# A change to a kernel

A Trainium2 kernel in raw Bass. Each change is traced through the code before it is run; then its result is given, and at the end why.

## The inputs

From the reference program:

~~~python
D_MODEL = 1024
BATCH = 1
SEQ = 1024
DEPTH = 1
DEC_BATCH = 8
DEC_SEQ = 4
PAST_LEN = 8192
PAGE_SIZE = 128
MIX_WIDTH = D_MODEL
POOL_WIDTH = MIX_WIDTH // 2
CONV_WIDTH = MIX_WIDTH - POOL_WIDTH
POOL_WINDOWS = (2, 4, 8, 16)
N_POOL_GROUPS = len(POOL_WINDOWS)
POOL_GROUP = POOL_WIDTH // N_POOL_GROUPS
POOL_STATE = max(POOL_WINDOWS) - 1
CONV_KERNEL = 31
CONV_STATE = CONV_KERNEL - 1
N_IN = POOL_WIDTH + 2 * CONV_WIDTH
PEER_HEADS = 8
PEER_KEY_DIM = 256
PEER_HALF = PEER_KEY_DIM // 2
N_KEYS = 128
N_EXPERTS = N_KEYS * N_KEYS
PEER_TOPK = 16
PEER_BLOCK = 128
N_MOD = 6
EPS = 1e-6
kernel_name = 'hybrid_pool_conformer_peer_adaln_step'
_drawn_inputs = setup_inputs
def setup_inputs(seed: int = 0) -> dict:
    key = jax.random.key(seed)
    ks = jax.random.split(key, 24)
    f32 = jnp.float32
    nrm = lambda k, shp, s: (jax.random.normal(k, shp, f32) * s).astype(f32)
    D = D_MODEL
    return {
        'x_prompt': nrm(ks[0], (BATCH, SEQ, D), 1.0),
        'x_sample': nrm(ks[1], (DEC_BATCH, DEC_SEQ, D), 1.0),
        'state_pool': nrm(ks[2], (DEPTH, DEC_BATCH, POOL_STATE, POOL_WIDTH), 1.0),
        'state_conv': nrm(ks[3], (DEPTH, DEC_BATCH, CONV_STATE, CONV_WIDTH), 0.5),
        'c_prompt': nrm(ks[4], (BATCH, D), 1.0),
        'c_sample': nrm(ks[5], (DEC_BATCH, D), 1.0),
        'w_ada': nrm(ks[6], (DEPTH, D, N_MOD * D), 0.5 * D ** -0.5),
        'b_ada': nrm(ks[7], (DEPTH, N_MOD * D), 0.02),
        'g_norm1': 1.0 + nrm(ks[8], (DEPTH, D), 0.05),
        'g_norm2': 1.0 + nrm(ks[9], (DEPTH, D), 0.05),
        'w_in': nrm(ks[10], (DEPTH, D, N_IN), D ** -0.5),
        'b_in': nrm(ks[11], (DEPTH, N_IN), 0.02),
        'w_pool': nrm(ks[12], (DEPTH, N_POOL_GROUPS, POOL_GROUP, POOL_GROUP), POOL_GROUP ** -0.5),
        'pool_scale': 1.0 + nrm(ks[13], (DEPTH, POOL_WIDTH), 0.1),
        'conv_w': nrm(ks[14], (DEPTH, CONV_KERNEL, 1, CONV_WIDTH), CONV_KERNEL ** -0.5),
        'conv_b': nrm(ks[15], (DEPTH, CONV_WIDTH), 0.02),
        'ln_g': 1.0 + nrm(ks[16], (DEPTH, CONV_WIDTH), 0.05),
        'ln_b': nrm(ks[17], (DEPTH, CONV_WIDTH), 0.02),
        'w_out': nrm(ks[18], (DEPTH, MIX_WIDTH, D), MIX_WIDTH ** -0.5),
        'b_out': nrm(ks[19], (DEPTH, D), 0.02),
        'w_query': nrm(ks[20], (DEPTH, D, PEER_HEADS * PEER_KEY_DIM), D ** -0.5),
        'sub_keys': nrm(ks[21], (DEPTH, PEER_HEADS, 2, N_KEYS, PEER_HALF), PEER_HALF ** -0.5),
        'u_table': nrm(ks[22], (DEPTH, N_EXPERTS, D), D ** -0.5),
        'v_table': nrm(ks[23], (DEPTH, N_EXPERTS, D), PEER_HEADS ** -0.5),
        'g_final': 1.0 + nrm(jax.random.fold_in(key, 99), (D,), 0.05),
    }
def setup_inputs(seed=0):
    import zlib
    import numpy as np
    out = dict(_drawn_inputs(seed))
    spreads = {}
    factors = {'g_norm2': 4.178,
     'b_in': 2.816,
     'pool_scale': 2.735,
     'conv_b': 8.0,
     'ln_g': 6.482,
     'ln_b': 21.447,
     'b_out': 6.887}
    for name, (base, spread) in spreads.items():
        noise = np.random.default_rng([zlib.crc32(name.encode()), seed]).standard_normal(out[name].shape)
        drawn = base * np.exp(spread * noise) if base else spread * noise
        out[name] = __import__('jax').numpy.asarray(drawn.astype(out[name].dtype))
    for name, factor in factors.items():
        out[name] = (out[name] * factor).astype(out[name].dtype)
    return out
~~~

## The kernel

This version passes the check below. Parts that the changes do not touch are left out, as marked.

~~~python
from contextlib import ExitStack
import concourse.bass as bass
from concourse import mybir
F32 = mybir.dt.float32
U32 = mybir.dt.uint32
ALU = mybir.AluOpType
ACT = mybir.ActivationFunctionType
AX = mybir.AxisListType.X
P = 128
D = 1024
KC = D // P
T = 1024
NB = T // P
NS = 8
TS = 4
S = NS * TS
NT = T + S
NR = 1 + NS
G = 4
WIN = [2, 4, 8, 16]
PS = 15
CK = 31
CS = CK - 1
# ... lines 24 to 28 left out
HALF = 512
CH = 4
NCH = P // CH
NSG = S // 4
PARTS = 4
PK = H * K // PARTS
PIECES = 6
NU = 6
NV = 6
RING = 3
LAST = NB - 1
SB = NB
GROUPS = [[0, 1], [2, 3, 4], [5, 6, 7, SB]]
# ... lines 42 to 46 left out
MAXN = MAXP + S
W_IN, W_OUT, W_Q = (2, 1, 0), (0, 1), (0, 1, 2, 3)
HK = KC // 2
def group_tiles(g):
    out = [("in", g, m, h) for m in range(3) for h in range(2)]
    out += [("out", g, n, i, h) for n in range(len(PASSES[g])) for i in range(2) for h in range(2)]
    return out + [("q", g, q, h) for q in range(PARTS) for h in range(2)]
HEAD = [t for t in group_tiles(0) if t[0] == "in"]
TAIL = [t for t in group_tiles(0) if t[0] != "in"]
TILES = [("ada", n, h) for n in range(4) for h in range(2)] + HEAD + [("ada", n, h) for n in range(4, 10) for h in range(2)]
TILES += [t for t in TAIL if t[0] == "out" or t[2] == 0] + [("ada", n, h) for n in (10, 11) for h in range(2)]
TILES += [t for t in TAIL if t[0] == "q" and t[2]]
FIRST = len(TILES)
# ... lines 60 to 66 stand in the diff
Q_NO = {t: i for i, t in enumerate(t for t in TILES if t[0] == "q")}
def rows(b):
    return P if b < NB else S
SCORES = [(part, b) for bs in GROUPS for part in range(PARTS) for b in bs]
# ... lines 71 to 73 left out
TOPS = [(part, b) for b in range(NB + 1) for part in range(PARTS)]
TOP_NO = {x: i for i, x in enumerate(TOPS)}
def query_steps(g):
    out = []
    for part in range(PARTS):
# ... lines 79 to 84 left out
def top_steps(todo):
    out = []
    for i, x in enumerate(todo):
        was = todo[i - 1:i]
        out += [("top", *x, 0)] + [("exp", *w) for w in was] + [("top", *x, 1), ("top", *x, 2)] + [("nrm", *w) for w in was]
        out += [("turn", w[1]) for w in was if w[0] == PARTS - 1] + [("top", *x, i) for i in range(3, PIECES)]
    return out + [("gap", 1), ("exp", *todo[-1]), ("gap", 1), ("nrm", *todo[-1]), ("turn", todo[-1][1])]
def mixer_steps(g):
    bs = GROUPS[g]
    out = [("state",), ("gap", 1)] if SB in bs else []
# ... lines 95 to 97 left out
    out += [("gap", 2)] if SB in bs else []
# ... lines 99 to 102 left out
    for n, bl in enumerate(PASSES[g]):
# ... lines 104 to 110 left out
        if SB in bl:
            out += [("gap", 4), ("norm", SB), ("gap", 2), ("turn2", SB)]
# ... lines 113 to 115 left out
def lay_out():
    slots = [[] for _ in range((NB + 1) * NCH)]
    load = [0] * len(slots)
# ... lines 119 to 123 left out
    def fill(items, at, room):
        last = at
        for i in items:
            if i[0] == "gap":
                at = max(at, last + i[1])
                continue
            while load[at] >= (room if at >= NCH else 8):
                at += 1
            slots[at].append(i)
            load[at] += cost(i)
            last = at
            if i[0] == "s":
                scored[i[1:]] = at
        return at
    def spread(items, s0, s1):
        n = sum(1 for i in items if i[0] == "top")
        at, last = float(s0), s0
        for i in items:
            if i[0] == "gap":
                at = max(at, last + i[1])
                continue
            if i[0] == "top" and i[3] == 0 and i[1:3] in scored:
                at = max(at, scored[i[1:3]] + 4)
            last = int(at)
            slots[last].append(i)
# ... lines 149 to 165 stand in the diff
          u_table, v_table, g_final, y_prompt, y_sample, pool_prompt, conv_prompt, pool_sample, conv_sample):
    x1_dram = nc.dram_tensor("x1_scratch", [NT, D], F32, kind="Internal").ap()
    h2_dram = nc.dram_tensor("h2_scratch", [NB + 1, P, D], F32, kind="Internal").ap()
    s_dram = nc.dram_tensor("score_scratch", [NB + 1, PARTS, P, 4 * NKEY], F32, kind="Internal").ap()
    mod_dram = nc.dram_tensor("mod_scratch", [12, P, P], F32, kind="Internal").ap()
    with ExitStack() as ctx:
        def sb(name, shape, dt=F32):
            return ctx.enter_context(nc.sbuf_tensor(name, shape, dt))
        def sem(name):
            return ctx.enter_context(nc.semaphore(name))
        ps = [ctx.enter_context(nc.psum_tensor(f"bank{i}", [P, HALF], F32)) for i in range(8)]
# ... lines 177 to 193 left out
        gt1 = sb("gt1", [P, D])
        mod2 = sb("mod2", [P, 3, D])
        S2, A2, GT2 = range(3)
        gfin = sb("gfin", [P, D])
        wring = sb("wring", [P, 2, HK, HALF])
# ... lines 199 to 201 left out
        bout = hbuf[0:1, KC * MAXN - D:KC * MAXN]
# ... lines 203 to 218 left out
        xr = sb("xr", [P, 2, D])
        sst = sb("sst", [P, 2, 4])
        nst = sb("nst", [P, 2, 4])
        u_ring = sb("u_ring", [P, NU, D])
        v_ring = sb("v_ring", [P, NV, D])
        h2 = sb("h2", [P, 2, D])
        y = sb("y", [P, D])
        scratch = sb("scratch", [P, D])
# ... lines 227 to 252 left out
        xflat = act_x[:, :, :, :].rearrange("p a j c -> p (a j c)")
        bada = xflat[:, 0:12 * P].rearrange("p (n c) -> p n c", n=12)
        g2q = xflat[:, 12 * P:14 * P].rearrange("p (n c) -> p n c", n=2)
# ... lines 256 to 261 stand in the diff
        diag0 = u_ring[:, :, :].rearrange("p a (b k) -> p (a b) k", k=P)
        csil, prow, cwrow = h2[0:NR, 1, :], h2[0:36, 0, 0:P], h2[0:CK * G, 0, P:2 * P]
        sprow, scrow = xr[0:NS * PS, 1, 0:GW], xr[0:NS * CS // 2, 0, :].rearrange("p (h n) -> p h n", h=2)
        def diag_at(g, c, j):
            d = c * CK + j
            if g == 0:
                d %= 56
                return diag0[:, d] if d < 48 else dring[:, d - 48]
# ... lines 270 to 276 stand in the diff
            if g == 0:
                first = c * CK + q * 4
                last = min(first + 4, (c + 1) * CK) - 1
                if last < DIAGS0:
                    return 0
                return (last - DIAGS0) // CK * NQ + (last - DIAGS0) % CK // 4 + 1
            first = c * CK + q * 4
            last = min(first + 4, (c + 1) * CK) - 1
            if last < 8:
                return batch_no(g, 0, 0)
# ... lines 287 to 299 stand in the diff
        s_in = [sem(f"s_in{i}") for i in range(2)]
        st_stored, y_stored = sem("st_stored"), sem("y_stored")
        const_ready, csil_ready, ct_ps, ct_ready, par_ps, par_ready, key_ps, key_ready, wp_ready = (
            sem(n) for n in ("const_ready", "csil_ready", "ct_ps", "ct_ready", "par_ps", "par_ready", "key_ps", "key_ready", "wp_ready"))
        mod_ps, mod_taken, modt_ps, modt_ready = (sem(n) for n in ("mod_ps", "mod_taken", "modt_ps", "modt_ready"))
        bada_zero, x_zero = sem("bada_zero"), sem("x_zero")
        xss, xstd, xn_ready, xt_ps, xt_taken, xs_ready = (
            sem(n) for n in ("xss", "xstd", "xn_ready", "xt_ps", "xt_taken", "xs_ready"))
        proj_ps, sig_ready, glu_done, hp_ready = (sem(n) for n in ("proj_ps", "sig_ready", "glu_done", "hp_ready"))
        diag_ready, diag_used, conv_taken, box_ready, pool_ps, pool_taken, head_ready = (
            sem(n) for n in ("diag_ready", "diag_used", "conv_taken", "box_ready", "pool_ps", "pool_taken", "head_ready"))
        mean_ps, xc_ready, sq_ready, var_ps, lnstd_ready, yn_ready, cm_ready = (
            sem(n) for n in ("mean_ps", "xc_ready", "sq_ready", "var_ps", "lnstd_ready", "yn_ready", "cm_ready"))
        zs_ps, zs_ready, new_ready, st_ps, st_ready = (sem(n) for n in ("zs_ps", "zs_ready", "new_ready", "st_ps", "st_ready"))
        mix_ps, x1_ready, ss_done, std_done, h2_ready, h2_ps, h2t_ready = (
            sem(n) for n in ("mix_ps", "x1_ready", "ss_done", "std_done", "h2_ready", "h2_ps", "h2t_ready"))
        out_used, q_used, q_ps, qt_ready, s_ps, s_taken, s_used, top_ready, exp_ready, found = (
            sem(n) for n in ("out_used", "q_used", "q_ps", "qt_ready", "s_ps", "s_taken", "s_used", "top_ready", "exp_ready", "found"))
        eidt_ps, eidt_ready, fold_ready = sem("eidt_ps"), sem("eidt_ready"), sem("fold_ready")
        u_free, v_free, gel_ready, act_ready, act_ps, act_taken, x_ready, acc_free, fin_ss, fin_std, y_ready = (
            sem(n) for n in ("u_free", "v_free", "gel_ready", "act_ready", "act_ps", "act_taken", "x_ready", "acc_free", "fin_ss", "fin_std", "y_ready"))
# ... lines 321 to 323 left out
        turned = [sum(1 for s_ in range((p + 1) * NCH) for step in steps[s_] if step[0] == "turn") for p in range(NB + 1)]
        def s_at(part, b):
            return s_sb[:, TOP_NO[part, b] % 2] if b else s0[:, part]
        def norm_tile(b):
            return h2[:, b] if b < 2 else xr_at("x1", b) if b < NB else xr_at("fold", SB)
# ... lines 329 to 331 left out
        def h2_cols(b):
            return h2t[3] if b == SB else h2t[GROUPS[GROUP_OF[b]].index(b)]
# ... lines 334 to 351 left out
        def projected_at(g, m, c):
            return 2 * G * (3 * g + m) + G + c + 1
        XUSE = []
# ... lines 355 to 361 left out
        for s_, todo in enumerate(steps):
            for step in todo:
# ... lines 364 to 374 left out
                elif kind == "norm":
                    transfers[s_ + 2].append(("h2", step[1]))
                    if step[1] == LAST:
                        transfers[s_ + 2].append(("mod2",))
# ... lines 379 to 385 left out
        for s_, todo in enumerate(steps):
            for step in todo:
                if step[0] == "top":
                    part, b, i = step[1:]
                    n = TOP_NO[part, b] + 2
                    if i == 3 and n < len(TOPS) and n >= PARTS + 2:
                        at = max(s_ + 1, spilled[TOPS[n]] + 1)
                        transfers[at].append(("scores", *TOPS[n]))
                        loaded_at[TOPS[n]] = at
                    elif i == 0 and n >= PARTS + 4:
                        assert loaded_at[part, b] < s_, (part, b)
        def tile_source(i):
            t = TILES[i]
            if t[0] == "in":
                w, n = w_in, W_IN[t[2]]
            else:
                w, n = {"ada": w_ada, "out": w_out, "q": w_query}[t[0]], t[-2]
            h = t[-1] * HK * P
            return w[0, h:h + HK * P, n * HALF:(n + 1) * HALF].rearrange("(k p) n -> p k n", p=P)
        def tile_after(*t):
            i = TILE_NO[t]
            return next((j for j in range(i + 1, len(TILES)) if PLACE[j] == PLACE[i]), None)
        V_LAST, U_ALL = LAST * P + CH * (NSG + 2), NB * P + NSG * CH
        def v_place(n):
            if n < V_LAST:
                return v_ring[:, n % NV], v_in[n % NV], n // NV
            k, m = (n - V_LAST) % (NV + NU), (n - V_LAST) // (NV + NU)
# ... lines 413 to 418 stand in the diff
            i = XNO[use]
            eng.wait_ge(xr_in[i % 2], 16 * sum(XDMAS[i % 2:i + 1:2]))
        block = ctx.enter_context(nc.Block())
        @block.sync
        def _(sp):
            def tile(i):
# ... lines 425 to 439 stand in the diff
                    was, a = XUSE[i - 2]
                    if was == "state":
                        sp.wait_ge(zs_ps, 1)
                    elif was == "x":
# ... lines 444 to 450 left out
                if use == "state":
                    if b == 0:
                        sp.dma_start(xr[0:NS * CS // 2, i % 2, :].rearrange("p (h n) -> p h n", h=2),
                                     state_conv[0].rearrange("(h b) s n -> (b s) h n", h=2)).then_inc(xr_in[i % 2], 16)
                    else:
                        sp.dma_start(xr[0:NS * PS, i % 2, 0:GW], state_pool[0].rearrange("b s n -> (b s) n")).then_inc(xr_in[i % 2], 16)
                elif use == "fold":
                    sp.wait_ge(x1_stored[SB % 2], 16 * (SB // 2 + 1))
                    for q in range(4):
                        sp.dma_start(xr[q * S:(q + 1) * S, i % 2], x1_dram[T:NT, :]).then_inc(xr_in[i % 2], 16)
                else:
                    src = x_prompt[0, b * P:(b + 1) * P, :] if b < NB else x_sample.rearrange("b t d -> (b t) d")
                    sp.dma_start(xr[0:rows(b), i % 2], src).then_inc(xr_in[i % 2], 16)
            def bout_load(g):
                sp.wait_ge(proj_ps, projected_at(g, 2, G - 1))
                sp.dma_start(bout, b_out).then_inc(bout_in, 16)
# ... lines 467 to 476 left out
            def h2_load(p):
                sp.wait_ge(h2_stored[p % 2], 16 * (p // 2))
                sp.wait_ge(u_free, P * (p - 1))
                sp.dma_start(h2[:, p % 2], h2_dram[p]).then_inc(h2_in, 16)
# ... lines 481 to 484 left out
            def scores_load(part, b):
                i, n = TOP_NO[part, b], SPILL_NO[part, b]
                sp.wait_ge(s_stored[n % 2], 16 * (n // 2 + 1))
                if i >= PARTS + 2:
                    sp.wait_ge(s_used, i - 1)
                sp.dma_start(s_sb[:, i % 2].rearrange("p a m -> p (a m)"), s_dram[b, part]).then_inc(s_in[i % 2], 16)
            def y_load(b):
                sp.wait_ge(x1_stored[b % 2], 16 * (b // 2 + 1))
                sp.dma_start(y[:, :], x1_dram[b * P:(b + 1) * P, :]).then_inc(y_in, 16)
            def y_store(b):
                sp.wait_ge(y_ready, b + 1)
                sp.dma_start(y_prompt[0, b * P:(b + 1) * P, :], y[:, :]).then_inc(y_stored, 16)
                sp.wait_ge(y_stored, (b + 1) * 16)
# ... lines 498 to 511 stand in the diff
                    sp.dma_start(pool_prompt[0, 0], st_out[0:PS, 0]).then_inc(st_stored, 16)
                elif s == 1:
                    sp.dma_start(conv_prompt[0, 0], st_out[0:CS, 1]).then_inc(st_stored, 16)
                else:
                    for b in range(NS):
                        if s == 2:
                            sp.dma_start(pool_sample[0, b, PS - TS:PS, :], st_out[b * TS:(b + 1) * TS, 2]).then_inc(st_stored, 16)
                        else:
                            sp.dma_start(conv_sample[0, b, CS - TS:CS, :], st_out[b * TS:(b + 1) * TS, 3]).then_inc(st_stored, 16)
# ... lines 521 to 524 left out
            for j in range(4):
                sp.dma_start(bada[j * S:j * S + NR], b_ada[0].rearrange("(n j c) -> j n c", j=4, c=P)[j].unsqueeze(0).broadcast_to([NR, 12, P])
# ... lines 527 to 530 left out
            for row, n_rows, src in ((0, 12, b_in), (12, 4, conv_b), (16, 4, ln_g), (20, 4, ln_b), (24, 4, pool_scale), (28, 8, g_norm1)):
                sp.dma_start(prow[row:row + n_rows, :], src[0].rearrange("(c p) -> c p", p=P)).then_inc(par_in, 16)
            sp.dma_start(cwrow, conv_w[0, :, 0, :].rearrange("j (c p) -> (j c) p", p=P)).then_inc(par_in, 16)
            tile(3)
            xr_load(1)
# ... lines 536 to 543 stand in the diff
                    sp.dma_start(wpn[:, :, :], w_pool[0].rearrange("g c d -> c g d")).then_inc(wp_in, 16)
                elif i == TILE_NO["in", 0, 1, 0]:
# ... lines 546 to 572 stand in the diff
            for part in range(2):
                scores_load(part, 1)
            sp.dma_start(pool_sample[0, :, 0:PS - TS, :], state_pool[0, :, TS:PS, :]).then_inc(st_stored, 16)
            sp.dma_start(conv_sample[0, :, 0:CS - TS, :], state_conv[0, :, TS:CS, :]).then_inc(st_stored, 16)
            for s, todo in enumerate(transfers):
                for t in todo:
                    if t[0] == "xr":
                        xr_load(t[1])
                    elif t[0] == "bout":
                        bout_load(t[1])
# ... lines 583 to 592 left out
                    elif t[0] == "gt1":
                        sample_gt1()
                    elif t[0] == "mod2":
                        sample_mod2()
                p = s // NCH
                if s % NCH == NCH - 2 and 0 < p < NB:
                    h2_load(p + 1)
                if s % NCH == 3 and p >= 2:
                    y_store(p - 2)
                    y_load(p - 1)
            y_store(LAST)
            for j in range(TS):
                sp.dma_start(y[j * S:j * S + NS, :], x1_dram[T:NT, :].rearrange("(r j) d -> j r d", j=TS)[j]).then_inc(y_in, 16)
                sp.dma_start(mod2[j * S:j * S + NS, GT2].rearrange("p (n j c) -> p n j c", n=2, j=4),
                             mod_dram[10:12].rearrange("n (j q) c -> q n j c", q=S)[1:NR]).then_inc(gt2_in, 16)
            sp.wait_ge(y_ready, NB + 1)
            for j in range(TS):
                sp.dma_start(y_sample[:, j, :], y[j * S:j * S + NS, :]).then_inc(y_stored, 16)
            sp.wait_ge(y_stored, NB * 16 + TS * 16)
            sp.wait_ge(st_stored, 16 * (4 + 2 * NS))
        @block.gpsimd
        def _(pool):
# ... lines 615 to 633 left out
                pool.memset(iota[:, k:k + 1], float(k))
            for q in range(4):
                pool.drain()
# ... lines 637 to 642 stand in the diff
                    if b < NB:
                        pool.wait_ge(found, TOP_NO[k // PK, b] + 1)
                    else:
# ... lines 646 to 649 left out
                pool.indirect_dma_start(u_ring[:, n % NU], None, u_table[0], bass.IndirectOffsetOnAxis(ap=col, axis=0)
                                        ).then_inc(u_in[n % NU], 16)
            def v_fetch(b, i):
# ... lines 653 to 655 left out
                if n == 0:
                    pool.wait_ge(q_ps, 2 * PARTS)
# ... lines 658 to 668 left out
            for p in range(NB + 1):
                for c in range(NCH):
# ... lines 671 to 676 left out
                    if p == 0 and c == NCH // 2:
                        pool.wait_ge(mod_taken, 12)
# ... lines 679 to 683 left out
        def _(act):
            act.wait_ge(c_in, 32)
            act.activation(csil, csil, ACT.Silu).then_inc(csil_ready, 1)
            def diagonals(g, c, q):
                n = batch_freed(g, c, q)
                if n:
                    act.wait_ge(diag_used, n)
                for j in range(4 * q, min(4 * q + 4, CK)):
                    last = act.activation(diag_at(g, c, j), ident[:, :], ACT.Copy, scale=cw[:, j, c:c + 1])
                last.then_inc(diag_ready, 1)
            def x_root(b):
                act.wait_ge(xss, b + 1)
                n = rows(b)
                act.activation(sst[0:n, b % 2, 1:2], sst[0:n, b % 2, 0:1], ACT.Sqrt, bias=eps_c[0:n, :], scale=1.0 / D).then_inc(xstd, 1)
# ... lines 698 to 707 left out
            def projected(g, m, c):
                if m == 1:
                    return
                act.wait_ge(proj_ps, projected_at(g, m, c))
# ... lines 712 to 722 left out
            def convolved(g, c):
                act.wait_ge(diag_used, batch_no(g, c, NQ - 1) + 1)
# ... lines 725 to 748 left out
            def h2_root(b):
                act.wait_ge(ss_done, b + 1)
                act.activation(nst[:, b % 2, 1:2], nst[:, b % 2, 0:1], ACT.Sqrt, bias=eps_c[:, :], scale=1.0 / D).then_inc(std_done, 1)
# ... lines 752 to 790 left out
            def spread(b, i):
                act.wait_ge(act_taken, b + 1)
                if b == 0 and i == 0:
                    act.wait_ge(x_zero, 1)
                n = b * P + S * i
                if n >= 2 * S:
                    act.wait_ge(v_free, n - S)
                if b < NB:
                    src = actt[:, :].rearrange("p (j r) -> p j r", j=4)[:, :, 8 * i:8 * i + 8]
                else:
                    src = actt[:, 0:S].rearrange("p (r j) -> p j r", j=TS)
                spots = act_x[:, i % 2, :, XB:XB + 8 * S].rearrange("p j (r c) -> p j r c", c=S)[:, :, :, 0]
                act.activation(spots, src, ACT.Copy).then_inc(x_ready, 1)
            def fin_root(b):
                act.wait_ge(fin_ss, b + 1)
                act.activation(st[:, 3:4], st[:, 2:3], ACT.Sqrt, bias=eps_c[:, :], scale=1.0 / D).then_inc(fin_std, 1)
            def next_tile(*used):
                i = tile_after(*used)
                if i is not None:
                    act.wait_ge(*tile_used(BEFORE[i]))
                    act.dma_start(places[PLACE[i]], tile_source(i)).then_inc(w_at[PLACE[i]], 16)
            def keys(i):
                act.wait_ge(key_ps, i + 1)
                act.activation(keyt[:, 4 * i:4 * i + 4, :], ps[7 - i % 2][:, :].rearrange("p (a m) -> p a m", a=4), ACT.Copy).then_inc(key_ready, 1)
            x_root(0)
# ... lines 816 to 826 stand in the diff
                    projected(0, m, c)
                    if m == 0:
# ... lines 829 to 835 stand in the diff
                    for c, w in enumerate(WIN):
                        act.activation(wpw[:, c, :], wpn[:, c, :], ACT.Copy, scale=1.0 / w)
                    act.drain()
                    act.activation(wpn[:, :, :], wpn[:, :, :], ACT.Copy, scale=-1.0).then_inc(wp_ready, 1)
            for c in range(PE_CONV):
                while made < len(ahead) and batch_freed(0, *ahead[made]) <= batch_no(0, c, NQ - 1) + 1:
                    diagonals(0, *ahead[made])
                    made += 1
# ... lines 844 to 856 left out
            for part in range(PARTS):
# ... lines 858 to 863 left out
            for p in range(NB + 1):
                for c in range(NCH):
                    if p and c == 0:
                        take_weights(p - 1)
                    if p and c in SPREAD_AT:
                        spread(p - 1, SPREAD_AT.index(c))
# ... lines 870 to 926 left out
        def _(dve):
            def modulation(n):
                dve.wait_ge(mod_ps, 2 * n + 2)
                if n >= 2:
                    if n - 2 < 4:
                        dve.wait_ge(modt_ps, n - 1)
                    else:
                        dve.wait_ge(mod_stored[n % 2], 16 * ((n - 6) // 2 + 1))
                m = modst[:, n % 2]
                last = dve.tensor_tensor(m, ps[n % 2][:, 0:P], bada[:, n], ALU.add)
                if n in (8, 9):
                    dve.drain()
                    last = dve.scalar_tensor_tensor(out=m, in0=m, scalar=1.0, in1=g2q[:, n - 8], op0=ALU.add, op1=ALU.mult)
                last.then_inc(mod_taken, 1)
# ... lines 941 to 956 left out
            def sample_columns():
                t0, n = cols(SB)
                dve.wait_ge(xt_taken, SB + 1)
# ... lines 960 to 963 left out
                dve.tensor_tensor(hs, hs, modt[:, 0, :, 1:NR].unsqueeze(3).broadcast_to(shape), ALU.add).then_inc(xs_ready, 1)
# ... lines 965 to 972 left out
            def glu(g, c):
                np, bank = prompt_cols(g), ps[PROJ[c]]
                dve.wait_ge(proj_ps, projected_at(g, 1, c))
# ... lines 976 to 1016 left out
            def centre(g):
# ... lines 1018 to 1020 left out
                dve.tensor_tensor(m, m, ps[4][:, 0:n].unsqueeze(1).broadcast_to([P, G, n]), ALU.subtract).then_inc(xc_ready, 1)
            def scale(g):
# ... lines 1023 to 1026 left out
                m = mixt[:, G:2 * G, 0:n]
                dve.tensor_tensor(m, m, rs[:, 0:n].unsqueeze(1).broadcast_to([P, G, n]), ALU.mult).then_inc(yn_ready, 1)
            def add_x(b):
# ... lines 1030 to 1036 stand in the diff
                dve.drain()
                dve.tensor_tensor(x, x, scratch[0:n, :], ALU.add).then_inc(x1_ready, 1)
                dve.drain()
                if b < NB:
                    dve.tensor_tensor_reduce(scratch[:, :], x, x, 1.0, 0.0, ALU.mult, ALU.add, nst[:, b % 2, 0:1]).then_inc(ss_done, 1)
                    dve.drain()
            def norm(b):
                x, h = xr_at("x1", b) if b < NB else xr_at("fold", SB), norm_tile(b)
# ... lines 1045 to 1051 stand in the diff
                r = nst[:, b % 2, 2:3]
                dve.reciprocal(r, nst[:, b % 2, 1:2])
                dve.drain()
                dve.scalar_tensor_tensor(out=h, in0=x, scalar=r, in1=mod2[:, A2], op0=ALU.mult, op1=ALU.mult)
                dve.drain()
                dve.tensor_tensor(h, h, mod2[:, S2], ALU.add).then_inc(h2_ready, 1)
                dve.drain()
            def top16(vals, idx, src, rep):
                dve.max(vals[:, 0:8], src)
                dve.drain()
                dve.match_replace(rep, vals[:, 0:8], src, -3.0e38)
                dve.max_index(idx[:, 0:8], vals[:, 0:8], src)
# ... lines 1064 to 1070 left out
            def pair_top(j):
                dve.tensor_tensor(comb.rearrange("p (a b) -> p a b", a=K), sv[:, 2 * j].unsqueeze(2).broadcast_to([P, K, K]),
                                  sv[:, 2 * j + 1].unsqueeze(1).broadcast_to([P, K, K]), ALU.add)
                dve.drain()
                top16(fv[:, j], fpos[:, j], comb, comb_rep)
            def key_numbers(a):
                shape = [P, 2, K, K]
                dve.tensor_tensor(hot[:, :, :, :], fhalff[:, :, a * K:(a + 1) * K].unsqueeze(3).broadcast_to(shape),
                                  iota[:, :].unsqueeze(1).unsqueeze(1).broadcast_to(shape), ALU.is_equal)
                dve.drain()
                dve.tensor_tensor(hot[:, :, :, :], hot[:, :, :, :], sif[:, a:4:2, :].unsqueeze(2).broadcast_to(shape), ALU.mult)
# ... lines 1082 to 1084 left out
            def piece(part, b, i):
# ... lines 1086 to 1088 left out
                if i == 0:
                    if b:
                        dve.wait_ge(s_in[n % 2], 16 * ((n - PARTS) // 2 + 1))
# ... lines 1092 to 1138 left out
            def chunk(b, c):
                if c == 0:
                    if b >= 2:
                        dve.wait_ge(h2_in, 16 * (b - 1))
# ... lines 1143 to 1149 left out
            def weigh(b):
                if b < NB:
                    dve.wait_ge(gel_ready, PARTS * (b + 1))
                    dve.tensor_tensor(act_w[:, :], dot[:, b % 2], gate[:, b % RING].rearrange("p h k -> p (h k)"), ALU.mult)
                else:
                    dve.wait_ge(gel_ready, PARTS * NB + 1)
# ... lines 1156 to 1163 left out
            def finish(b):
                dve.wait_ge(v_free, P * (b + 1) if b < NB else P * NB + S)
                dve.wait_ge(gt2_in, 16 if b < NB else 16 * (1 + TS))
                for i in range(2):
                    dve.tensor_tensor(scratch[:, i * HALF:(i + 1) * HALF], acc[i][:, :], mod2[:, GT2, i * HALF:(i + 1) * HALF], ALU.mult)
                dve.drain().then_inc(acc_free, 1)
                dve.wait_ge(y_in, 16 * (b + 1 if b < NB else NB + TS))
# ... lines 1171 to 1176 left out
                dve.scalar_tensor_tensor(out=y[:, :], in0=y[:, :], scalar=st[:, 5:6], in1=gfin[:, :], op0=ALU.mult, op1=ALU.mult).then_inc(y_ready, 1)
# ... lines 1178 to 1181 left out
            modulation(0)
            norm_x(0)
            modulation(1)
# ... lines 1185 to 1189 left out
            modulation(2)
            modulation(3)
# ... lines 1192 to 1194 left out
            dve.scalar_tensor_tensor(out=modt[:, 1], in0=m[:, KC:2 * KC, 0:NR], scalar=1.0, in1=g1t.unsqueeze(2).broadcast_to([P, KC, NR]),
                                     op0=ALU.add, op1=ALU.mult).then_inc(modt_ready, 1)
            for c in range(G):
# ... lines 1198 to 1211 stand in the diff
                add_x(b)
                norm(b)
            for i in range(PIECES):
                piece(0, 0, i)
            modulation(10)
            modulation(11)
            dve.wait_ge(gfin_in, 16)
            for p in range(NB + 1):
                for c in range(NCH):
                    if p < NB or c < NSG:
                        chunk(p, c)
                    slot = p * NCH + c - DVE_LAG
                    for step in steps[slot] if slot >= 0 else []:
# ... lines 1225 to 1232 left out
                        elif kind == "x" and step[1] == SB:
# ... lines 1234 to 1267 left out
        def _(pe):
            def tile(*t):
                i = TILE_NO[t]
                pe.wait_ge(w_at[PLACE[i]], 16 * (NTH[i] + 1))
                return places[PLACE[i]]
            def modulation(n):
                if n >= 2:
                    pe.wait_ge(mod_taken, n - 1)
                bank = ps[n % 2]
                for h in range(2):
                    w = tile("ada", n, h)
                    for k in range(HK):
                        for j in range(4):
                            last = pe.matmul(bank[j * S:(j + 1) * S, 0:P], ct[:, h * HK + k, :], w[:, k, j * P:(j + 1) * P],
                                             start=(h + k == 0), stop=(h * HK + k == KC - 1))
                    last.then_inc(mod_ps, 1)
            def modulation_turned(n):
                pe.wait_ge(mod_taken, n + 1)
                pe.transpose(ps[6][:, n * P:(n + 1) * P], modst[:, n % 2], ident[:, :]).then_inc(modt_ps, 1)
            def keys_turned(i):
                pe.wait_ge(key_in, 16)
                if i >= 2:
                    pe.wait_ge(key_ready, i - 1)
                for a in range(4):
                    last = pe.transpose(ps[7 - i % 2][:, a * P:(a + 1) * P], krow[:, 4 * i + a, :], ident[:, :])
                last.then_inc(key_ps, 1)
# ... lines 1294 to 1304 left out
            def project(g, m, h, c):
# ... lines 1306 to 1320 left out
                last.then_inc(proj_ps, 1)
            def convolve(g, c, q0, q1):
                np = prompt_cols(g)
                if q0 == 0:
                    pe.wait_ge(glu_done, g * G + c + 1)
                    if c == 0:
                        pe.wait_ge(hp_ready, g * G + G)
                    if SB in GROUPS[g]:
                        pe.wait_ge(conv_taken, g * G + c)
                    elif c >= 2:
                        pe.wait_ge(conv_taken, g * G + c - 1)
                for q in range(q0, q1):
                    pe.wait_ge(diag_ready, batch_no(g, c, q) + 1)
                    for j in range(4 * q, min(4 * q + 4, CK)):
                        last = pe.matmul(ps[2 + c % 2][:, 0:np], diag_at(g, c, j), zc[:, c, j:j + np], start=(j == 0), stop=(j == CK - 1))
                        if SB in GROUPS[g]:
                            last = pe.matmul(ps[7][:, c * S:(c + 1) * S], diag_at(g, c, j), zcs[:, c, :, j:j + TS],
                                             start=(j == 0), stop=(j == CK - 1))
                    last.then_inc(diag_used, 1)
            def pool_out(g, c):
# ... lines 1341 to 1344 left out
                if SB in GROUPS[g]:
# ... lines 1346 to 1352 left out
                if SB in GROUPS[g]:
                    box = (box_bs[:, c - 1] if c % 2 else box_as[:, c])[:, :, BX:BX + TS]
                    pe.matmul(ps[7][:, P + c * S:P + (c + 1) * S], wpn[:, c, :], zps[:, c, :, PS:PS + TS], start=True, stop=False)
# ... lines 1356 to 1370 left out
            def mix(b, p, i, h):
                g = GROUP_OF[b]
                w = tile("out", g, p, i, h)
# ... lines 1374 to 1380 stand in the diff
                bank = ps[pair(b)[i]][0:n, :]
                if h == 0:
                    pe.matmul(bank, ones1[0:1, 0:n], bout[:, i * HALF:(i + 1) * HALF], start=True, stop=False)
# ... lines 1384 to 1427 left out
            def numbers(b, p):
                pe.wait_ge(found, TOP_NO[PARTS - 1, b] + 1)
# ... lines 1430 to 1444 left out
            def states_out(s):
# ... lines 1446 to 1451 left out
                for c in range(G):
                    src = (zp[:, c, t:t + PS], zc[:, c, t:t + CS], new_rows[:, 0, c], new_rows[:, 1, c])[s]
# ... lines 1454 to 1456 left out
            def weights(b):
                pe.wait_ge(act_ready, b + 1)
                pe.wait_ge(eidt_ready, turned[min(b, LAST)])
# ... lines 1460 to 1465 left out
            def tokens(b, c):
# ... lines 1467 to 1471 left out
                n_rows = NCH if b < NB else NSG
                a = XB + 31 * r - 8 * i
                for j0 in (0, 2):
# ... lines 1475 to 1478 left out
                    for h in range(2):
                        for j in (j0, j0 + 1):
                            n = b * P + 4 * c + j
                            last = pe.matmul(acc[h][j * S:(j + 1) * S, :], act_x[:, i % 2, j, a:a + S],
                                             v_place(n)[0][:, h * HALF:(h + 1) * HALF], start=(c == 0), stop=(c == n_rows - 1))
# ... lines 1484 to 1491 left out
            modulation(0)
# ... lines 1493 to 1495 left out
            modulation(1)
            modulation(2)
# ... lines 1498 to 1502 left out
            modulation(3)
            modulation_turned(2)
            modulation_turned(3)
            for m in range(3):
# ... lines 1507 to 1524 stand in the diff
            variance(0)
            for b in GROUPS[0]:
                for i in range(2):
                    for h in range(2):
                        mix(b, 0, i, h)
            for part in range(PARTS):
# ... lines 1531 to 1536 left out
                if part == 0:
                    modulation(10)
                    modulation(11)
            for p in range(NB + 1):
                for c in range(NCH):
# ... lines 1542 to 1545 left out
                    for step in steps[p * NCH + c]:
# ... lines 1547 to 1553 left out
                        elif kind == "conv":
                            convolve(step[1], step[2], 2 * step[3], 2 * step[3] + 2)
# ... lines 1556 to 1596 left out
~~~

## The check

Each version is built for the chip and then run in the instruction-level simulator with its race detector on. The run must end, and the outputs must be finite and agree with the reference within bounds. A version can fail by a data race, a semaphore race, a deadlock, NaN or inf, wrong values, a read of memory that it has not written, or a refusal by the build. The simulator fills memory that was never written with NaN and refuses most reads of bytes that still belong to an earlier tile.

## Change 1, to the kernel above

~~~diff
--- before.py
+++ after.py
@@ -60,7 +60,7 @@
 for g_ in range(1, NG):
     TILES += group_tiles(g_)
 TILE_NO = {t: i for i, t in enumerate(TILES)}
-PLACE = [i % 4 if i < FIRST else (i - FIRST) % 2 for i in range(len(TILES))]
+PLACE = [i if i < 8 else i % 4 if i < FIRST else (i - FIRST) % 2 for i in range(len(TILES))]
 NTH = [sum(1 for j in range(i) if PLACE[j] == PLACE[i]) for i in range(len(TILES))]
 BEFORE = [max([j for j in range(i) if PLACE[j] == PLACE[i]], default=None) for i in range(len(TILES))]
 OUT_NO = {t: i for i, t in enumerate(t for t in TILES if t[0] == "out")}
@@ -149,17 +149,17 @@
             if i[0] == "top":
                 at += max(s1 - at, 1) / n
                 n -= 1
-    at = 2
+    at = 5
     for g in range(1, NG):
         steps = mixer_steps(g) + [("gap", 1)] + query_steps(g)
         if SB in GROUPS[g]:
             steps += [("state_out", s) for s in range(4)]
         at = fill(steps, at, ROOM[g])
-    first = [("exp", 0, 0), ("nrm", 0, 0)] + top_steps([(part, 0) for part in range(1, PARTS)] + [(part, 1) for part in range(PARTS)])
-    spread(first, 0, NCH)
-    for b in range(2, NB):
-        spread(top_steps([(part, b) for part in range(PARTS)]), (b - 1) * NCH + 8, b * NCH + 5)
-    spread(top_steps([(part, SB) for part in range(PARTS)]), LAST * NCH + 6, NB * NCH - 3)
+    spread(top_steps([(part, 0) for part in range(1, PARTS)]), 0, 18)
+    slots[5] += [("exp", 0, 0), ("nrm", 0, 0)]
+    for b in range(1, NB):
+        spread(top_steps([(part, b) for part in range(PARTS)]), 18 + 30 * (b - 1), 18 + 30 * b)
+    spread(top_steps([(part, SB) for part in range(PARTS)]), 18 + 30 * LAST, NB * NCH - 3)
     return slots
 def build(nc, x_prompt, x_sample, state_pool, state_conv, c_prompt, c_sample, w_ada, b_ada, g_norm1, g_norm2,
           w_in, b_in, w_pool, pool_scale, conv_w, conv_b, ln_g, ln_b, w_out, b_out, w_query, sub_keys,
@@ -256,6 +256,7 @@
         more = [v_ring[:, 2 * i:2 * i + 2, :].rearrange("p a (b n) -> p (a b) n", n=HALF) for i in range(2)]
         ct = y[:, 0:KC * S].rearrange("p (k r) -> p k r", k=KC)
         modst = y[:, KC * S:KC * S + 2 * P].rearrange("p (n c) -> p n c", n=2)
+        more += [r[:, a:a + 2, :].rearrange("p a (b n) -> p (a b) n", n=HALF) for r, a in ((u_ring, 0), (u_ring, 2), (u_ring, 4), (v_ring, 4))]
         places = [wring[:, 0], wring[:, 1]] + more
         krow = v_ring[:, 4:6, :].rearrange("p a (b k) -> p (a b) k", k=P)
         s0 = v_ring[:, 4:6, :].rearrange("p a (b c k) -> p (a b) c k", b=2, k=P)
@@ -270,7 +271,7 @@
             return dring[:, d % 8]
         NQ = 8
         DIAGS0 = 56
-        PE_CONV = 2
+        PE_CONV = 1
         def batch_no(g, c, q):
             return (g * G + c - (PE_CONV if g else 0)) * NQ + q
         def batch_freed(g, c, q):
@@ -287,13 +288,15 @@
             return batch_no(g, (last - 8) // CK, (last - 8) % CK // 4) + 1
         c_in, par_in, wp_in, key_in, bada_in, g2_in, gfin_in = (
             sem(n) for n in ("c_in", "par_in", "wp_in", "key_in", "bada_in", "g2_in", "gfin_in"))
-        w_at = [sem(f"w_at{i}") for i in range(4)]
+        w_at = [sem(f"w_at{i}") for i in range(8)]
         xr_in = [sem(f"xr_in{i}") for i in range(2)]
-        bout_in, gt1_in, mod2_in, gt2_in, h2_in, y_in = (
-            sem(n) for n in ("bout_in", "gt1_in", "mod2_in", "gt2_in", "h2_in", "y_in"))
+        bout0_in, gt1_in, mod2_in = (sem(n) for n in ("bout0_in", "gt1_in", "mod2_in"))
+        bout_in, gt1s_in, mod2s_in, gt2_in, h2_in, y_in = (
+            sem(n) for n in ("bout_in", "gt1s_in", "mod2s_in", "gt2_in", "h2_in", "y_in"))
         u_in = [sem(f"u_in{i}") for i in range(NU)]
         v_in = [sem(f"v_in{i}") for i in range(NV)]
         mod_stored = [sem(f"mod_stored{i}") for i in range(2)]
+        mod_last = sem("mod_last")
         x1_stored = [sem(f"x1_stored{i}") for i in range(2)]
         h2_stored = [sem(f"h2_stored{i}") for i in range(2)]
         s_stored = [sem(f"s_stored{i}") for i in range(2)]
@@ -413,6 +416,9 @@
             if k < NV:
                 return v_ring[:, k], v_in[k], V_LAST // NV + m
             return u_ring[:, k - NV], u_in[k - NV], U_ALL // NU + m
+        def mod_row(eng, out, n, r, count, ready):
+            src = mod_dram[2 * n:2 * n + 2].rearrange("n (j q) c -> q n j c", q=S)[r]
+            eng.dma_start(out.rearrange("p (n j c) -> p n j c", n=2, j=4), src.unsqueeze(0).broadcast_to([count, 2, 4, P])).then_inc(ready, 16)
         def xr_at(*use):
             return xr[:, XNO[use] % 2]
         def xr_wait(eng, *use):
@@ -425,15 +431,6 @@
                 if BEFORE[i] is not None:
                     sp.wait_ge(*tile_used(BEFORE[i]))
                 sp.dma_start(places[PLACE[i]], tile_source(i)).then_inc(w_at[PLACE[i]], 16)
-            def mod_store(n):
-                sp.wait_ge(mod_taken, n + 1)
-                sp.dma_start(mod_dram[n], modst[:, n % 2]).then_inc(mod_stored[n % 2], 16)
-            def mod_row(out, n, r, count, ready):
-                src = mod_dram[2 * n:2 * n + 2].rearrange("n (j q) c -> q n j c", q=S)[r]
-                sp.dma_start(out.rearrange("p (n j c) -> p n j c", n=2, j=4), src.unsqueeze(0).broadcast_to([count, 2, 4, P])).then_inc(ready, 16)
-            def mod_wait(n):
-                for i in range(2):
-                    sp.wait_ge(mod_stored[i], 16 * (n - 1))
             def xr_load(i):
                 use, b = XUSE[i]
                 if i >= 2:
@@ -498,14 +495,14 @@
             def sample_gt1():
                 sp.wait_ge(x1_ready, NB)
                 for r in range(NS):
-                    mod_row(gt1[r * TS:(r + 1) * TS, :], 2, 1 + r, TS, gt1_in)
+                    mod_row(sp, gt1[r * TS:(r + 1) * TS, :], 2, 1 + r, TS, gt1s_in)
             def sample_mod2():
                 sp.wait_ge(h2_ready, NB)
                 for q in range(4):
                     for r in range(NS):
                         p0 = q * S + r * TS
                         for a, n in ((S2, 3), (A2, 4)):
-                            mod_row(mod2[p0:p0 + TS, a], n, 1 + r, TS, mod2_in)
+                            mod_row(sp, mod2[p0:p0 + TS, a], n, 1 + r, TS, mod2s_in)
             def state_store(s):
                 sp.wait_ge(st_ready, s + 1)
                 if s == 0:
@@ -536,8 +533,6 @@
             for i in range(4, FIRST + 2):
                 tile(i)
                 was = TILES[i - 4]
-                if was[0] == "ada" and was[1] >= 4 and was[2]:
-                    mod_store(was[1])
                 if was[0] == "q" and was[3]:
                     spill(was[2], 1)
                 if i == TILE_NO["in", 0, 0, 0]:
@@ -546,27 +541,22 @@
                     for j in range(4):
                         sp.dma_start(g2q[j * S:j * S + NR], g_norm2[0].rearrange("(i j c) -> j i c", i=2, j=4)[j].unsqueeze(0).broadcast_to([NR, 2, P])
                                      ).then_inc(g2_in, 16)
+                    sp.wait_ge(mod_ps, 8)
                     sp.dma_start(krow, sub_keys[0].rearrange("h p m k -> m (h p) k")).then_inc(key_in, 16)
-                elif i == TILE_NO["ada", 9, 1]:
-                    mod_wait(2)
-                    mod_row(gt1[:, :], 2, 0, P, gt1_in)
-                elif i == TILE_NO["out", 0, 0, 1, 1]:
-                    bout_load(0)
-                    mod_wait(3)
-                    mod_row(mod2[:, S2], 3, 0, P, mod2_in)
-                elif i == TILE_NO["q", 0, 0, 1]:
-                    mod_wait(4)
-                    mod_row(mod2[:, A2], 4, 0, P, mod2_in)
-                    sp.dma_start(gfin[:, :], g_final.rearrange("(a d) -> a d", a=1).broadcast_to([P, D])).then_inc(gfin_in, 16)
                 elif i == TILE_NO["out", 0, 0, 0, 1]:
                     xr_load(2)
                     xr_load(3)
+                elif i == TILE_NO["q", 0, 0, 1]:
+                    sp.dma_start(gfin[:, :], g_final.rearrange("(a d) -> a d", a=1).broadcast_to([P, D])).then_inc(gfin_in, 16)
                 elif i == TILE_NO["q", 0, 2, 1]:
+                    for n in (10, 11):
+                        sp.wait_ge(mod_taken, n + 1)
+                        sp.dma_start(mod_dram[n], modst[:, n % 2]).then_inc(mod_last, 16)
                     x1_store(0)
                     x1_store(1)
             spill(PARTS - 1, 1)
-            mod_wait(5)
-            mod_row(mod2[:, GT2], 5, 0, P, gt2_in)
+            sp.wait_ge(mod_last, 16 * 2)
+            mod_row(sp, mod2[:, GT2], 5, 0, P, gt2_in)
             xr_load(4)
             xr_load(5)
             y_load(0)
@@ -637,6 +627,16 @@
                 pool.affine_select(out=sel[:, :], in_=sel[:, :], compare_op=ALU.not_equal, fill=1.0, base=-q * S,
                                    pattern=[[-1, S]], channel_multiplier=1)
             pool.drain().then_inc(const_ready, 1)
+            pool.wait_ge(proj_ps, projected_at(0, 2, G - 1))
+            pool.dma_start(bout, b_out).then_inc(bout0_in, 16)
+            for n in range(4, 10):
+                pool.wait_ge(mod_taken, n + 1)
+                pool.dma_start(mod_dram[n], modst[:, n % 2]).then_inc(mod_stored[n % 2], 16)
+                if n % 2:
+                    for i in range(2):
+                        pool.wait_ge(mod_stored[i], 16 * (n // 2 - 1))
+                    out, ready = {5: (gt1[:, :], gt1_in), 7: (mod2[:, S2], mod2_in), 9: (mod2[:, A2], mod2_in)}[n]
+                    mod_row(pool, out, n // 2, 0, P, ready)
             def u_fetch(b, k):
                 n = b * P + k
                 if k % PK == 0:
@@ -816,11 +816,11 @@
             x_root(1)
             act.wait_ge(par_ready, 1)
             ahead = [(c, q) for c in range(PE_CONV) for q in range(NQ)]
-            for c, q in ahead[:2]:
-                diagonals(0, c, q)
             act.wait_ge(modt_ready, 1)
             for b in GROUPS[0]:
                 x_columns(b)
+            for c, q in ahead[:2]:
+                diagonals(0, c, q)
             made = 2
             for m in (0, 2):
                 for c in range(G):
@@ -829,7 +829,7 @@
                         diagonals(0, *ahead[made])
                         made += 1
                 if m == 0:
-                    while batch_freed(0, *ahead[made]) == 0:
+                    while made < len(ahead) and batch_freed(0, *ahead[made]) == 0:
                         diagonals(0, *ahead[made])
                         made += 1
                     act.wait_ge(wp_in, 16)
@@ -1030,7 +1030,10 @@
                 n = rows(b)
                 x = xr_at("x1", b)[0:n]
                 dve.wait_ge(mix_ps, b + 1)
-                dve.wait_ge(gt1_in, 16 if b < NB else 16 * (1 + NS))
+                if b < NB:
+                    dve.wait_ge(gt1_in, 16)
+                else:
+                    dve.wait_ge(gt1s_in, 16 * NS)
                 xr_wait(dve, "x1", b)
                 for h in range(2):
                     dve.tensor_tensor(scratch[0:n, h * HALF:(h + 1) * HALF], ps[pair(b)[h]][0:n, :], gt1[0:n, h * HALF:(h + 1) * HALF], ALU.mult)
@@ -1045,7 +1048,10 @@
                 if b == SB:
                     xr_wait(dve, "fold", SB)
                     dve.tensor_tensor_reduce(scratch[:, :], x, x, 1.0, 0.0, ALU.mult, ALU.add, nst[:, b % 2, 0:1]).then_inc(ss_done, 1)
-                dve.wait_ge(mod2_in, 16 * (2 if b < NB else 2 + 4 * NS * 2))
+                if b < NB:
+                    dve.wait_ge(mod2_in, 16 * 2)
+                else:
+                    dve.wait_ge(mod2s_in, 16 * 4 * NS * 2)
                 if 2 <= b < NB:
                     dve.wait_ge(x1_stored[b % 2], 16 * (b // 2 + 1))
                 dve.wait_ge(std_done, b + 1)
@@ -1198,14 +1204,10 @@
                 glu(0, c)
             dve.drain()
             taps(PE_CONV, G)
-            modulation(4)
-            modulation(5)
             boxes(0)
-            modulation(6)
-            modulation(7)
             dve.wait_ge(g2_in, 16 * 4)
-            modulation(8)
-            modulation(9)
+            for n in range(4, 10):
+                modulation(n)
             centre(0)
             scale(0)
             for b in GROUPS[0]:
@@ -1374,7 +1376,10 @@
                 t0, n = cols(b)
                 first = i == 0 and h == 0
                 if first and b == GROUPS[g][0]:
-                    pe.wait_ge(bout_in, 16 * (g + 1))
+                    if g:
+                        pe.wait_ge(bout_in, 16 * g)
+                    else:
+                        pe.wait_ge(bout0_in, 16)
                     pe.wait_ge(cm_ready, g + 1)
                 if first and p:
                     pe.wait_ge(h2t_ready, b - 1)
@@ -1507,18 +1512,14 @@
                 for h in range(2):
                     for c in range(G):
                         project(0, m, h, c)
-            convolve(0, 0, 0, NQ)
-            modulation(4)
-            modulation(5)
-            convolve(0, 1, 0, NQ)
-            modulation(6)
-            modulation(7)
+            for c in range(PE_CONV):
+                convolve(0, c, 0, NQ)
+            keys_turned(0)
+            keys_turned(1)
+            for n in range(4, 10):
+                modulation(n)
             for c in range(G):
                 pool_out(0, c)
-            modulation(8)
-            modulation(9)
-            keys_turned(0)
-            keys_turned(1)
             mean(0)
             keys_turned(2)
             keys_turned(3)
~~~

### Trace

1. Hunks in order.
- `PLACE`: tiles 0–7 get places 0–7; later tiles before `FIRST` keep `i % 4`. `NTH` and `BEFORE` follow.
- `lay_out`: `at = 5`, new spread ranges, `("exp", 0, 0), ("nrm", 0, 0)` appended to slot 5.
- `more +=`: places 4, 5, 6 are `u_ring[:, 0:2]`, `[2:4]`, `[4:6]`; place 7 is `v_ring[:, 4:6]`.
- `PE_CONV` goes from 2 to 1.
- Semaphores: eight `w_at`, plus `bout0_in`, `gt1s_in`, `mod2s_in`, `mod_last`.
- `mod_row` takes an engine; `mod_store` and `mod_wait` are removed.
- Sample rows count on `gt1s_in` and `mod2s_in`.
- SP loop: `mod_ps >= 8` before the `krow` load; stores 10 and 11 on `mod_last`; the `gt1`, `mod2` and `bout_load(0)` loads leave.
- Pool: `bout` load, stores 4–9, three `mod_row` loads.
- ACT: the first two diagonal batches move after `x_columns`; the `while` gets a bound.
- DVE: split waits, and modulations 4–9 run after `boxes(0)`.
- PE: `bout0_in` wait; order is convolve, keys 0 and 1, modulations 4–9, `pool_out`.

2. Places. Tiles 0–7 are `("ada", n, h)` for n < 4, at index 2n+h. HEAD is 8–13 and ada 4..9 are 14–25. Places 4–7 each hold one tile: ada(2,0), ada(2,1), ada(3,0), ada(3,1). Each view is [P, 4, 512], which matches `wring[:, i]` with HK = 4. Tile 8 has place 0, `BEFORE` 0 and `NTH` 1, so PE waits for 32 on `w_at[0]`. Tile 12 has `BEFORE` 8 and `NTH` 2, so it waits for 48. The counts are consistent.

3. Place 7 against `krow` (both `v_ring[:, 4:6]`). `modulation(n)` increments `mod_ps` once per h, so modulation 3 ends at 8. `sp.wait_ge(mod_ps, 8)` precedes the `krow` DMA, and PE read tile 7 only after `w_at[7]`. This orders both the write-after-write and the write-after-read. PE reaches modulation 3 using only tiles 0–7 and loads issued earlier, while the wait sits at i = 10, so no cycle forms.

4. Places 4–6 against `diag0 = u_ring`. For g = 0, c = 0, j runs 0..30 and d < 48. `diag0[:, d]` is row d//8 of `u_ring`, so rows 0–3, which are places 4 and 5. These are read by `modulation(2)`. Do the ACT writes follow those reads? The diagonals now come after `act.wait_ge(modt_ready, 1)`. `modt_ready` is incremented by the DVE op after `modulation(2)` and `modulation(3)`, and DVE `modulation(3)` waits `mod_ps >= 8`. If lines 1192–1194 also increment `modt_ready`, they still follow that wait. Closed by `dve.wait_ge(mod_ps, 2 * n + 2)`. The first `u_fetch` waits on `found`, far later.

5. `PE_CONV = 1` on ACT. `ahead` has 8 batches and `made` starts at 2. The m = 0 loop adds up to 4, giving 6. With last ≤ 30 < 56, `batch_freed` is 0, so the `while` makes batches 6 and 7 and stops at `made < len(ahead)`. Line 828 shows `if m == 0`, so m = 2 makes none. `batch_no(1, 0, 0)` = (4−1)·8 = 24 under the formula as printed. Group 0 increments `diag_used` only 8 times. With the old value, (4−2)·8 = 16 matched two convolutions of 8 batches. With PE_CONV = 1 the formula must give 8 for (1,0,0), but it gives (4 − 1)·8 = 24. The true offset removes the channels not done on PE, G − PE_CONV. With G = 4, that equals PE_CONV only when PE_CONV = 2.

6. Following the mismatch. `def batch_no(g, c, q): return (g * G + c - (PE_CONV if g else 0)) * NQ + q` is printed unchanged in the diff. In group 0, PE runs `for c in range(PE_CONV): convolve(0, c, 0, NQ)`, which gives `diag_used` = 8. ACT makes `ahead`, which gives `diag_ready` = 8. DVE handles the other channels with `taps(PE_CONV, G)`.
- Group 1, c = 0, q = 0, on ACT: first = 0, last = 3 < 8, so `batch_freed` returns `batch_no(1, 0, 0)` = 24. `diagonals` then does `act.wait_ge(diag_used, 24)`.
- In the passing version this is 16, exactly the count left by group 0. Now only 8 exist.
- `diag_used` grows only in `convolve`, and there PE first waits `diag_ready >= batch_no(1, 0, 0) + 1` = 25. `diag_ready` stands at 8 and grows only in `diagonals`.
- On these lines, ACT's wait for 24 needs PE, and PE's wait for 25 needs ACT. Even at the end of the kernel neither count could move from 8.
The step lists for groups 1 and 2 are partly left out. The printed `kind == "conv"` line passes `step[1]` as g, so group 1 convolves on PE. This hang holds on every schedule that reaches group 1.

7. Can something fail earlier? Consider the modulation chain. PE `modulation(n)` waits `mod_taken >= n−1`. DVE `modulation(6)` waits `mod_stored[0] >= 16`, which is store 4; n = 9 waits `mod_stored[1] >= 32`, which is store 7; n = 10 waits `mod_stored[0] >= 48`, which is store 8; n = 11 waits 48 on index 1, which is store 9. Pool issues 4, 6, 8 and 5, 7, 9, so each semaphore reaches 48. Store 6 is issued after the Pool waited for 16 on both semaphores at n = 5, so no two DMAs share a semaphore unordered. Pool first waits `proj_ps >= projected_at(0, 2, 3)` = 16+4+3+1 = 24, which PE reaches before the convolution. No cycle appears.

8. PSUM banks in the new PE order. Modulations use banks 0 and 1, keys use 7 and 6, and the convolution uses bank 2. Modulation 4 previously followed `convolve(0, 0)`, with its `hp_ready` and `glu_done` waits, and it still does. `keys_turned(0)` and `keys_turned(1)` now come earlier. Some of the earlier readers of banks 6 and 7, and `PROJ`, are in lines left out. If `PROJ` includes 6 or 7, the ACT reads in `projected(0, 2, c)` might be unordered with the key transposes. `convolve` waits `hp_ready >= 4` at c = 0, which probably counts those reads. The deciding lines are not printed. The ACT position of `keys(i)` is also left out. PE keys 0 and 1 need no `key_ready`, so they do not wait on ACT's `keys`.

9. `bout` aliases the tail of `hbuf`. The Pool load carries the same `proj_ps` wait that `bout_load(0)` had. `mix` waits `bout0_in` for g = 0 and `16 * g` on `bout_in` for later groups, which matches loads 1 and 2. The DMA is a plain fp32 copy into SBUF, legal from GpSimd.

10. Split counts. `gt1s_in` gets NS DMAs, and the wait is 16·8. `mod2s_in` gets 4·8·2 DMAs, and the wait matches. `mod2_in` gets 2 DMAs and its wait of 32 is the full count. `mod_last` gets 2 DMAs and is waited at 32 before the GT2 row reads `mod_dram[10:12]`. SP waits `mod_taken >= 12` at tile q(0,2,1). PE runs modulations 10 and 11 after part 0, from tiles already issued, so this resolves.

11. Layout. The ranges give b = 7 slots 198–228 and SB 228–253. Block b's tops end at 18+30b, at or before 32b only from b = 9. But chunk p consumes block p's results from slot 32p, while the old ranges ended at b·32+5. For b = 1 the new end is 48 against the old 32, and for b = 7 it is 228 against 229. Early blocks therefore finish later than before. Whether a consumer is blocked, and whether the `loaded_at` assert holds, depends on lines left out. A fault there would be a further hang or a build refusal.

12. Weighing. The `batch_no` offset of step 6 is a certain hang, at the latest at the first group-1 convolution. The possible race of step 8 and the possible assert of step 11 rest on unseen lines. The forecast is a deadlock.

Verdict before the run: it deadlocks (chance of passing: 5 in 100).

### Result

The version deadlocked.

~~~text
DeadlockException: Deadlock detected!
simulate(): machine quiescent with 49 timeline(s) still parked — deadlock:
  core 0 I-10894: parked on SemWait { wait: SyncWait { sync_type: semaphore, id: 177, ant_name: Some("diag_used"), wait_mode: sem_ge_imm, wait_value: Some(24), wait_reg: None }, receive_overhead_ns: 11 }
  core 0 I-17790: parked on SemWait { wait: SyncWait { sync_type: semaphore, id: 168, ant_name: Some("xn_ready"), wait_mode: sem_ge_imm, wait_value: Some(3), wait_reg: None }, receive_overhead_ns: 29 }
~~~

## Trying a fix

Step 6 of the trace found this: the message's `diag_used` wait for 24 is `batch_no(1, 0, 0)`, while `PE_CONV = 1` leaves 8. The `xn_ready` wait for 3 likely follows. Group 1 must subtract `G - PE_CONV`; mending `batch_no` also mends `batch_freed`, `convolve` and `convolved`.

~~~diff
--- before.py
+++ after.py
@@ -274,5 +274,5 @@
         PE_CONV = 1
         def batch_no(g, c, q):
-            return (g * G + c - (PE_CONV if g else 0)) * NQ + q
+            return (g * G + c - (G - PE_CONV if g else 0)) * NQ + q
         def batch_freed(g, c, q):
             if g == 0:
~~~

Group 1 now starts at (4 - 3) * 8 = 8, the exact count left by group 0, and later groups keep 32 batches each, so both sides of the circular wait can move. The risks are left-out lines that assume two convolved channels, and the appended `("exp", 0, 0)` in slot 5, which now follows every piece of part 1 and could meet a wait or a reuse of `fv`. The fix is likelier than not to be enough. Chance of passing: 73 in 100.

The patched version passed the check.

The run confirms that an offset of `G - PE_CONV` cures the hang, and neither risk named in the forecast showed; nothing was run on a chip. That the `xn_ready` wait followed from the same stall was a guess at left-out lines, though no such wait stayed parked afterwards. The patch gives up no overlap and no part of the change, and adds no order. The printed lines show no other place to mend.

## Why change 1 failed

A wait for at least a count ends only if that many increments can arrive without work that itself needs the wait to end, and the count must be high enough to cover the increments that the waiter depends on. In this code, the numbering of later groups must therefore skip the channels that group 0 leaves to `taps(PE_CONV, G)`. With `PE_CONV = 2` and `G = 4`, `PE_CONV` and `G - PE_CONV` were both 2, which protected the line before the change. A chip would hang too (not run): the Trainium skill, "Debugging Trainium Hangs", lists unsatisfiable semaphore waits as a cause of hangs.

The trace in hindsight. Steps 5 and 6 decided it, with the right cause and the value 24. The number in step 7 holds: `projected_at(0, 2, 3)` = 2·4·2 + 4 + 3 + 1 = 24. Step 11 is loose in one phrase: "the old ranges ended at b·32+5" holds for b = 2 to 7, while b = 1 ended at 32, as the step itself then states. Steps 4, 8 and 11 rested in part on left-out lines. The patched version keeps the early `keys_turned` and the new layout, so the simulator shows neither the race of step 8 nor the assert or hang of step 11.

To carry over. When a change alters a constant that sets how much work one engine does, recompute every formula that turns it into a semaphore wait value and compare with the increments counted from the loops. An expression such as `PE_CONV` against `G - PE_CONV` can agree by coincidence at the old value.
